# A change to a kernel

A Trainium2 kernel in Tile. Each change is traced through the code before it is run; then its result is given, and at the end why.

## The inputs

From the reference program:

~~~python
D_MODEL = 1024
BATCH = 1
SEQ = 2048
DEPTH = 1
CTX_LEN = 256
GRID_W = 64
HEAD_SIZE = 64
N_HEADS_A = 16
WIDTH_A = N_HEADS_A * HEAD_SIZE
WIDTH_B = D_MODEL
CONV_K = 31
LORA_W = 64
LORA_A = 64
RWKV_COLS = 3 * WIDTH_A + 2 * LORA_W + 2 * LORA_A
IN_COLS = RWKV_COLS + WIDTH_A + 2 * WIDTH_B + WIDTH_B + 2 * D_MODEL
MOD_COLS = 3 * D_MODEL
NORM_EPS = 1e-6
LNX_EPS = 64e-5
LN_EPS = 1e-5
kernel_name = 'bidir_rwkv7_conformer_hybrid_dit'
_first_inputs = setup_inputs
_narrow_inputs = setup_inputs
~~~

The reference program's inputs, by name, type and shape:

~~~text
x: float32 [1, 2048, 1024]
c: float32 [1, 1024]
ctx: float32 [1, 256, 1024]
c_ctx: float32 [1024]
norm_w: float32 [1, 1024]
w_mod: float32 [1, 1024, 3072]
b_mod: float32 [1, 3072]
w_in: float32 [1, 1024, 9472]
mu_shift: float32 [1, 3328]
w0: float32 [1, 2, 1024]
w2: float32 [1, 2, 64, 1024]
a0: float32 [1, 2, 1024]
a2: float32 [1, 2, 64, 1024]
k_k: float32 [1, 1024]
k_a: float32 [1, 1024]
r_k: float32 [1, 16, 64]
lnx_w: float32 [1, 1024]
lnx_b: float32 [1, 1024]
conv_w: float32 [1, 31, 1024]
conv_b: float32 [1, 1024]
cln_w: float32 [1, 1024]
cln_b: float32 [1, 1024]
w_proj_a: float32 [1, 1024, 1024]
w_proj_b: float32 [1, 1024, 1024]
w_out: float32 [1, 1024, 1024]
final_norm_w: float32 [1024]
~~~

## The kernel

This version passes the check below. Parts that the changes do not touch are left out, as marked.

~~~python
import math
from contextlib import ExitStack
import concourse.bass as bass
import concourse.tile as tile
from concourse import mybir
from concourse._compat import with_exitstack
from concourse.masks import make_identity
F32 = mybir.dt.float32
F16 = mybir.dt.float16
I32 = mybir.dt.int32
AF = mybir.ActivationFunctionType
ALU = mybir.AluOpType
PSUM = bass.MemoryType.PSUM
DRAM = bass.MemoryType.DRAM
P = 128
NK = 8
D = 1024
TC = 256
TL = 2048
T = TC + TL
L = 64
NCH = T // L
NPAIR = 8
LAM = -math.exp(-0.5)
GRID_W = 64
CONV_K = 31
HALO = CONV_K // 2
LNX_EPS = 64e-5
LN_EPS = 1e-5
NORM_EPS = 1e-6
SEGS = [(0, 256)] + [(TC + 512 * i, 512) for i in range(4)]
C_MU, C_W0, C_A0, C_KK, C_KA, C_RK, C_LW, C_LB, C_CB, C_CLW, C_CLB, C_NW, C_BM, C_CW = (
    0, 26, 42, 58, 66, 74, 82, 90, 98, 106, 114, 122, 130, 154)
NPP = 154 + 31 * 8
NEARLY = 12
NCV = 2
WB2 = 3
NSUB = 4
FSI = ()
FEND = 0.82
NWB = 6
@with_exitstack
def kernel_body(ctx, tc, x, xT, cc, pp, w_in, w_mod, w_lora, w_pa, w_pb, w_out, fnw, bmg, out):
    nc = tc.nc
    V, S, G, PE = nc.vector, nc.scalar, nc.gpsimd, nc.tensor
    def pool(stk, name, bufs, side="left", psum=False):
        kw = dict(space=PSUM) if psum else dict(side=side)
        return stk.enter_context(tc.tile_pool(name=name, bufs=bufs, reuse_waits="tile", **kw))
    cp = ctx.enter_context(tc.tile_pool(name="cp", bufs=1))
    dr = ctx.enter_context(tc.tile_pool(name="dr", bufs=1, space=DRAM))
    bkD = [dr.tile([P, 2, NCH, 2, L], F32, name=f"bkD{p}") for p in range(NPAIR)]
    arD = [dr.tile([P, 2, NCH, 2, L], F32, name=f"arD{p}") for p in range(NPAIR)]
    vD = [dr.tile([P, 2, T], F32, name=f"vD{p}") for p in range(NPAIR)]
    boD = [dr.tile([P, TL], F32, name=f"boD{p}") for p in range(NPAIR)]
    gaD = [dr.tile([P, TL], F32, name=f"gaD{p}") for p in range(NPAIR)]
    maD = [dr.tile([P, TL], F32, name=f"maD{p}") for p in range(NPAIR)]
    yaD = [dr.tile([P, TL], F32, name=f"yaD{p}") for p in range(NPAIR)]
    mbD = [dr.tile([P, TL], F32, name=f"mbD{p}") for p in range(NPAIR)]
    zcD = [dr.tile([P, TL], F32, name=f"zcD{p}") for p in range(NPAIR)]
    gbD = [dr.tile([P, TL], F32, name=f"gbD{p}") for p in range(NPAIR)]
    mgD = [dr.tile([P, TL], F32, name=f"mgD{p}") for p in range(NPAIR)]
    TA = [dr.tile([P, 2, NCH, 32], F32, name=f"TA{p}") for p in range(NPAIR)]
    TB = [dr.tile([2, 32, 2, NCH, 32], F32, name=f"TB{p}") for p in range(NPAIR)]
    cuD = [[dr.tile([P, 32, 32], F32, name=f"cu{a}{b}") for b in range(2)] for a in range(2)]
    grD = dr.tile([D], F32, name="grD")
    loD = dr.tile([P, 4, T], F16, name="loD")
    ident = cp.tile([P, P], F32, name="ident")
    make_identity(nc, ident)
    ones = cp.tile([P, P], F32, name="ones")
    G.memset(ones, 1.0)
    bones = cp.tile([P, P], F32, name="bones")
# ... lines 72 to 74 left out
    msk = cp.tile([P, 2, P], F32, name="msk")
    G.memset(msk, 1.0)
    for d in range(2):
        for hh in range(2):
            for tt in range(2):
                m = msk[hh * 64:hh * 64 + 64, d, tt * 64:tt * 64 + 64]
                incl = (d == 0 and tt == 1)
                G.affine_select(out=m, in_=m, compare_op=ALU.is_ge, fill=0.0,
                                base=0 if incl else -1, pattern=[[1, 64]], channel_multiplier=-1)
    par = cp.tile([P, NPP], F32, name="par")
    nc.sync.dma_start(par, pp)
    hpar = cp.tile([P, 58], F32, name="hpar")
    V.tensor_scalar(hpar, par[:, 0:58], 0.5, None, op0=ALU.mult)
    omu = cp.tile([P, 26], F32, name="omu")
    V.tensor_scalar(omu, par[:, C_MU:C_MU + 26], -1.0, 1.0, op0=ALU.mult, op1=ALU.add)
    hka = cp.tile([P, 8], F32, name="hka")
    V.tensor_scalar(hka, par[:, C_KA:C_KA + 8], 0.5, None, op0=ALU.mult)
    oka = cp.tile([P, 8], F32, name="oka")
    V.tensor_scalar(oka, hka, -1.0, 1.0, op0=ALU.mult, op1=ALU.add)
    hkk = cp.tile([P, 8], F32, name="hkk")
    V.tensor_scalar(hkk, par[:, C_KK:C_KK + 8], 0.5, None, op0=ALU.mult)
    hcl = cp.tile([P, 16], F32, name="hcl")
    V.tensor_scalar(hcl, par[:, C_CLW:C_CLW + 16], 0.5, None, op0=ALU.mult)
    eps = cp.tile([P, 3], F32, name="eps")
# ... lines 99 to 101 left out
    mk32 = cp.tile([P, 1, 32], F32, name="mk32")
# ... lines 103 to 106 left out
    PL = cp.tile([P, NPAIR, 2, NCH], F32, name="PL")
    mod = cp.tile([P, 16, 2], F32, name="mod")
    modA = cp.tile([P, 8, 2], F32, name="modA")
    smask = cp.tile([P, 4], F32, name="smask")
    G.memset(smask, 1.0)
    i4 = cp.tile([P, P], F32, name="i4")
# ... lines 113 to 115 left out
    smask2 = cp.tile([P, 2], F32, name="smask2")
# ... lines 117 to 120 left out
    def pow2(pool, src, n):
        f = pool.tile([P, n], F32, name="p2f", bufs=2)
        V.tensor_scalar(f, src, 1e-30, 1e30, op0=ALU.max, op1=ALU.min)
        t = pool.tile([P, n], I32, name="p2t", bufs=2)
        V.tensor_scalar(t, f.bitcast(I32), 1, None, op0=ALU.logical_shift_right)
        V.tensor_scalar(t, t, 0x1FC00000, None, op0=ALU.add)
        V.tensor_scalar(t, t, 0x7F800000, None, op0=ALU.bitwise_and)
        t2 = pool.tile([P, n], I32, name="p2x", bufs=2)
        V.tensor_scalar(t2, t, 0x7F800000, None, op0=ALU.bitwise_xor)
        sc = pool.tile([P, 2 * n], F32, name="p2s", bufs=8)
        V.tensor_scalar(sc[:, 0:n], t2.bitcast(F32), 2.0 ** 13, None, op0=ALU.mult)
        V.tensor_scalar(sc[:, n:2 * n], t.bitcast(F32), 2.0 ** -14, None, op0=ALU.mult)
        return sc
    def load_w1(src, wp, wbufs):
        wf = wp.tile([P, NK, P], F32, name="wf", bufs=1)
        nc.sync.dma_start(wf, src)
        ss = wp.tile([P, 1], F32, name="wss", bufs=2)
        if wp is wp1:
            jk = wp.tile([P, NK, P], F16, name="wjk", bufs=1)
        else:
            jk = fp.tile([P, NK, P], F16, name="wjk", tag="f5", bufs=4)
        S.activation(jk, wf, AF.Square, accum_out=ss)
        return wf, wbufs, ss
    def load_w2(st, wp, pspool, tag):
        wf, wbufs, ss = st
        hi = wp.tile([P, NK, P], F16, name="whi", bufs=wbufs)
        lo = wp.tile([P, NK, P], F16, name="wlo", bufs=wbufs)
        pf = pspool.tile([P, 512], F32, name="pf2", tag=tag)
        PE.matmul(pf[:, 0:1], ones, ss, start=True, stop=True)
        sc = pow2(wp, pf[:, 0:1], 1)
        S.activation(hi, wf, AF.Copy, scale=sc[:, 0:1])
        V.scalar_tensor_tensor(lo, wf, sc[:, 0:1], hi, op0=ALU.mult, op1=ALU.subtract)
        return hi, lo, sc[:, 1:2]
    def load_w(src, wp, pspool, tag, wbufs):
        return load_w2(load_w1(src, wp, wbufs), wp, pspool, tag)
    def mm3(ps, whi, wlo, xhi, xlo):
        for k in range(NK):
            PE.matmul(ps, whi[:, k, :], xhi(k), start=(k == 0), stop=False)
            PE.matmul(ps, whi[:, k, :], xlo(k), start=False, stop=False)
            PE.matmul(ps, wlo[:, k, :], xhi(k), start=False, stop=(k == NK - 1))
    sh_ = ctx.enter_context(ExitStack())
    hp = pool(sh_, "hp", 1)
    hH = hp.tile([P, NK, TL], F16, name="hH")
    hL = hp.tile([P, NK, TL], F16, name="hL")
    cs = cp.tile([P, NK, 2], F32, name="cs")
    hsc = cp.tile([P, 2], F32, name="hsc")
    lsc = cp.tile([P, 5], F32, name="lsc")
    s1 = ctx.enter_context(ExitStack())
    hc = pool(s1, "hc", 1, "right")
    hHc = hc.tile([P, NK, TC], F16, name="hHc")
    hLc = hc.tile([P, NK, TC], F16, name="hLc")
    wp1 = pool(s1, "wp1", 1)
    p1 = pool(s1, "p1", 1)
    psg = pool(s1, "psg", 3, psum=True)
    psk = pool(s1, "psk", 1, psum=True)
    s0 = ctx.enter_context(ExitStack())
    p0 = pool(s0, "p0", 2)
    ps0 = pool(s0, "ps0", 2, psum=True)
    nc.sync.dma_start(cs, cc)
    ct0 = p0.tile([P, NK, 2], F32, name="ct0", bufs=1)
    S.activation(ct0, cs, AF.Tanh, scale=0.5)
    V.scalar_tensor_tensor(ct0, ct0, 1.0, cs, op0=ALU.add, op1=ALU.mult)
    V.tensor_scalar(cs, ct0, 0.5, None, op0=ALU.mult)
    xts, rss = {}, {}
    def load_x(si):
        t0, w = SEGS[si]
        xts[si] = p0.tile([P, NK, 512], F32, name="xt", tag="xt", bufs=2)
        for k in range(0, NK, 4):
            nc.sync.dma_start(xts[si][:, k:k + 4, :w], xT[:, k:k + 4, t0:t0 + w])
    def stats(si):
        t0, w = SEGS[si]
        pq = ps0.tile([P, 512], F32, name="pq")
        for k in range(NK):
            sq = p0.tile([P, 512], F32, name="sq", tag="sx", bufs=3)
            S.activation(sq[:, :w], xts[si][:, k, :w], AF.Square)
            PE.matmul(pq[:, :w], ones, sq[:, :w], start=(k == 0), stop=(k == NK - 1))
        rs = p0.tile([P, 512], F32, name="rs")
        S.activation(rs[:, :w], pq[:, :w], AF.Ln, scale=1.0 / D, bias=eps[:, 0:1])
        S.activation(rs[:, :w], rs[:, :w], AF.Exp, scale=-0.5)
        rss[si] = rs
    def make_h(si):
        t0, w = SEGS[si]
        j = 1 if si == 0 else 0
        xt, rs = xts.pop(si), rss.pop(si)
        dh = hHc if si == 0 else hH[:, :, t0 - TC:t0 - TC + w]
        dl = hLc if si == 0 else hL[:, :, t0 - TC:t0 - TC + w]
        for k in range(NK):
            xs = p0.tile([P, 512], F32, name="xs", tag="sx", bufs=3)
            V.scalar_tensor_tensor(xs[:, :w], xt[:, k, :w], mA[:, k, j:j + 1], rs[:, :w], op0=ALU.mult, op1=ALU.mult)
            S.activation(dh[:, k, :], xs[:, :w], AF.Identity, bias=mS[:, k, j:j + 1])
            V.scalar_tensor_tensor(dl[:, k, :], xs[:, :w], mS[:, k, j:j + 1], dh[:, k, :], op0=ALU.add, op1=ALU.subtract)
    load_x(0)
    pmo = ps0.tile([P, 32], F32, name="pmo", bufs=1)
    for nb in range(4):
        pm = ps0.tile([2, 512], F32, name="pm", tag="pq")
        for k2 in range(4):
            wm = p0.tile([P, 2, 512], F32, name="wm", bufs=2)
# ... lines 218 to 220 left out
        mrow = p0.tile([2, 512], F32, name="mrow", tag="sx", bufs=3)
# ... lines 222 to 232 left out
    hb = p0.tile([P, NK, 2], F32, name="hb", bufs=1)
    hs_ = p0.tile([P, 3], F32, name="hs_", bufs=1)
    S.activation(hb, modA, AF.Square, scale=46.0, accum_out=hs_[:, 0:1])
    S.activation(hb, mod[:, 0:8, :], AF.Square, scale=1.5, accum_out=hs_[:, 1:2])
    V.tensor_tensor(hs_[:, 2:3], hs_[:, 0:1], hs_[:, 1:2], op=ALU.add)
    pq = ps0.tile([P, 512], F32, name="pq")
    PE.matmul(pq[:, 0:1], ones, hs_[:, 2:3], start=True, stop=True)
    V.tensor_copy(hsc, pow2(p0, pq[:, 0:1], 1))
    mA = p0.tile([P, NK, 2], F32, name="mA", bufs=1)
    mS = p0.tile([P, NK, 2], F32, name="mS", bufs=1)
# ... lines 243 to 245 left out
    def load_gate(nb):
        wg = p0.tile([P, NK, 512], F32, name="xt", tag="xt", bufs=2)
        for k in range(0, NK, 4):
            nc.sync.dma_start(wg[:, k:k + 4, :], w_mod[nb, :, k:k + 4, :])
        gws.append(wg)
    def gate_row():
        for nb in range(2):
            pm = ps0.tile([2, 512], F32, name="pm", tag="pq")
            for k in range(NK):
                PE.matmul(pm, cs[:, k, :], gws[nb][:, k, :], start=(k == 0), stop=(k == 7))
            gsl = slice(nb * 512, nb * 512 + 512)
            mrow = p0.tile([2, 512], F32, name="mrow", tag="sx", bufs=3)
            V.tensor_copy(mrow, pm)
            brow = p0.tile([2, 512], F32, name="brow", tag="sx", bufs=3)
            nc.sync.dma_start(brow[0:1, :], bmg[gsl].unsqueeze(0))
            V.tensor_tensor(mrow[0:1, :], mrow[0:1, :], brow[0:1, :], op=ALU.add)
            nc.sync.dma_start(grD[gsl].unsqueeze(0), mrow[0:1, :])
    def gemm(wt, t0, w, pool, tag):
        ps = pool.tile([P, 512], F32, name="pg", tag=tag)
        if t0 == 0:
            mm3(ps[:, :w], wt[0], wt[1], lambda k: hHc[:, k, :], lambda k: hLc[:, k, :])
        else:
            mm3(ps[:, :w], wt[0], wt[1], lambda k: hH[:, k, t0 - TC:t0 - TC + w], lambda k: hL[:, k, t0 - TC:t0 - TC + w])
        return ps[:, :w]
    def gemm_parts(wt, t0, ps, nsub):
        o = t0 - TC
        for k in range(NK):
            PE.matmul(ps, wt[0][:, k, :], hH[:, k, o:o + 512], start=(k == 0), stop=False)
            PE.matmul(ps, wt[0][:, k, :], hL[:, k, o:o + 512], start=False, stop=False)
            PE.matmul(ps, wt[1][:, k, :], hH[:, k, o:o + 512], start=False, stop=(k == NK - 1))
            if (k + 1) % (NK // nsub) == 0 and k < NK - 1:
                yield
    def unscale(wt, f, pool, bufs=8):
        un = pool.tile([P, 1], F32, name="un", bufs=bufs)
        V.tensor_scalar(un, wt[2], hsc[:, 1:2], f, op0=ALU.mult, op1=ALU.mult)
        return un
    smk = p1.tile([P, 8, L + 1], F16, name="smk")
    G.memset(smk, 1.0)
    G.memset(smk[:, :, L:L + 1], 0.0)
    smb = p1.tile([P, 8, L + 1], F16, name="smb")
    G.memset(smb, 1.0)
    G.memset(smb[:, :, 0:1], 0.0)
    def tt():
        return pt.tile([P, 8, L + 1], F32, name="tt", tag="t", bufs=8)
    def t5():
        return tt().rearrange("p c l -> p (c l)")[:, 0:512]
    def load_cols(cts):
        ws = []
        for ct in cts:
            wt = load_w(w_in[ct], wp1, psk, "k", NWB)
            un = unscale(wt, 1.0, wp1)
            um = wp1.tile([P, 1], F32, name="um", bufs=8)
            V.tensor_tensor(um, un, omu[:, ct:ct + 1], op=ALU.mult)
            ws.append((wt, un, um, ct))
        return ws
    def project(ws, raws, si):
        t0, w = SEGS[si]
        raw = p1.tile([P, 3, 512], F32, name="raw", tag="raw", bufs=2)
        Ms = []
        for a, (wt, un, um, ct) in enumerate(ws):
            pg = gemm(wt, t0, w, psg, "pg")
            S.activation(raw[:, a, :w], pg, AF.Copy, scale=un)
            M = p1.tile([P, 512], F32, name="M", tag="M", bufs=8)
            S.activation(M[:, :w], pg, AF.Copy, scale=um)
            Ms.append(M)
        ed = p1.tile([P, 3, 64], F32, name="ed", bufs=2)
        if 1 <= si <= 3:
            G.tensor_copy(ed[:, :len(ws), :], raw[:, :len(ws), w - 64:w])
        raws[si] = (raw, Ms, ed)
    def mix(ws, raws, si):
        t0, w = SEGS[si]
        n = len(ws)
        raw, Ms, _ = raws[si]
        sh = p1.tile([P, 3, 512], F32, name="sh", tag="sh", bufs=1)
        if si == 0:
            G.memset(sh[:, :n, 0:1], 0.0)
            G.memset(sh[:, :n, w - 1:w], 0.0)
            nc.sync.dma_start(sh[0::2, :n, 1:w], raw[0::2, :n, 0:w - 1])
            nc.sync.dma_start(sh[1::2, :n, 0:w - 1], raw[1::2, :n, 1:w])
        else:
            e0, e1 = (64 if si == 1 else 1), (64 if si == 4 else 1)
            G.memset(sh[:, :n, 0:e0], 0.0)
            G.memset(sh[:, :n, w - e1:w], 0.0)
            nc.sync.dma_start(sh[0::4, :n, 1:w], raw[0::4, :n, 0:w - 1])
            nc.sync.dma_start(sh[1::4, :n, 0:w - 1], raw[1::4, :n, 1:w])
            nc.sync.dma_start(sh[2::4, :n, 64:w], raw[2::4, :n, 0:w - 64])
            nc.sync.dma_start(sh[3::4, :n, 0:w - 64], raw[3::4, :n, 64:w])
            if si > 1:
                nc.sync.dma_start(sh[2::4, :n, 0:64], raws[si - 1][2][2::4, :n, :])
            if si < 4:
                nc.sync.dma_start(sh[3::4, :n, w - 64:w], raws[si + 1][0][3::4, :n, 0:64])
            s4 = sh[:, :n, :].rearrange("p a (r w) -> p a r w", w=GRID_W)
            V.tensor_scalar(s4[:, :, :, 0], s4[:, :, :, 0], smask[:, 0:1], None, op0=ALU.mult)
            V.tensor_scalar(s4[:, :, :, GRID_W - 1], s4[:, :, :, GRID_W - 1], smask[:, 1:2], None, op0=ALU.mult)
        for a, (wt, un, um, ct) in enumerate(ws):
            V.scalar_tensor_tensor(Ms[a][:, :w], sh[:, a, :w], par[:, C_MU + ct:C_MU + ct + 1], Ms[a][:, :w], op0=ALU.mult, op1=ALU.add)
        return Ms
    def use_lora(si, Ms):
        t0, w = SEGS[si]
        S.activation(Ms[0][:, :w], Ms[0][:, :w], AF.Tanh)
        lx = p0.tile([P, 2, 2, 512], F16, name="lx", bufs=1)
        ss = p0.tile([P, 1], F32, name="lss", bufs=2)
        S.activation(lx[:, 0, 0, :w], Ms[1][:, :w], AF.Square, accum_out=ss)
        pf = psk.tile([P, 512], F32, name="pfl", tag="k")
        PE.matmul(pf[:, 0:1], ones, ss, start=True, stop=True)
        sc = pow2(p0, pf[:, 0:1], 1)
        V.tensor_scalar(lsc[:, si:si + 1], sc[:, 1:2], 0.5, None, op0=ALU.mult)
        for i, f in ((0, 2.0 ** 13), (1, sc[:, 0:1])):
            S.activation(lx[:, i, 0, :w], Ms[i][:, :w], AF.Copy, scale=f)
            V.scalar_tensor_tensor(lx[:, i, 1, :w], Ms[i][:, :w], f, lx[:, i, 0, :w], op0=ALU.mult, op1=ALU.subtract)
        for d in range(2):
            for part in range(2):
                nc.sync.dma_start(loD[part * 64:part * 64 + 64, d::2, t0:t0 + w], lx[d * 64:d * 64 + 64, :, part, :w])
    def new_units():
        Asb = pt.tile([P, 32, 32], F32, name="Asb", bufs=1)
        A21 = pt.tile([P, 32, 32], F32, name="A21", bufs=1)
        return Asb, A21
    later = []
    def invert(Asb, A21, stores):
        AU = pt.tile([P, 32, 32], F32, name="AU", tag="AU", bufs=1)
        V.transpose(AU.rearrange("p s t -> p t s"), Asb.rearrange("p u t -> p t u"))
        X = pt.tile([P, 32, 32], F32, name="X", bufs=1)
        G.memset(X, 0.0)
        G.memset(X.rearrange("p s t -> p (s t)")[:, ::33], 1.0)
        tmp = pt.tile([P, 256], F32, name="tmp", bufs=1)
# ... lines 371 to 376 left out
        DF = pt.tile([P, 32, 32], F32, name="DF", tag="AU", bufs=1)
        V.transpose(DF.rearrange("p u s -> p s u"), X)
        later.append(lambda: invert2(Asb, A21, DF, stores))
    def invert2(Asb, A21, DF, stores):
        for half in range(2):
            us = slice(16 * half, 16 * half + 16)
            pf = psF.tile([P, 16, 32], F32, name="pf")
# ... lines 384 to 387 left out
            for h in range(2):
                b1 = h * 64 + 32
                S.activation(DF[b1:b1 + 32, us, :], pf[b1:b1 + 32], AF.Copy)
            pf = psF.tile([P, 16, 32], F32, name="pf")
            for u in range(16):
# ... lines 393 to 395 left out
            for h in range(2):
                b0 = h * 64
                S.activation(A21[b0:b0 + 32, us, :], pf[b0:b0 + 32], AF.Copy)
        for (p, d, c0, n, u0) in stores:
            nc.sync.dma_start(TA[p][:, d, c0:c0 + n, :], Asb[:, u0:u0 + n, :])
            for h in range(2):
                nc.sync.dma_start(TB[p][h, :, d, c0:c0 + n, :], A21[h * 64:h * 64 + 32, u0:u0 + n, :])
    def products(si, p, t0, w, kM, rM, kkh, w2a2, units, ubase):
# ... lines 404 to 407 left out
        lt = pt.tile([P, 4, 512], F16, name="lt", bufs=1)
        nc.sync.dma_start(lt[:, :, :w], loD[:, :, t0:t0 + w])
        wlh, wll, uw, wsc = w2a2
        ua = pt.tile([P, 1], F32, name="ua", bufs=2)
        V.tensor_tensor(ua, wsc, lsc[:, SEGS.index((t0, w)):SEGS.index((t0, w)) + 1], op=ALU.mult)
        def lora(ps, q):
            PE.matmul(ps, wlh[:, q, :], lt[:, q, :w], start=True, stop=False)
            PE.matmul(ps, wll[0:64, q, :], lt[0:64, q, :w], start=False, stop=True)
        Asb, A21 = units
        sgs, Eis, tas, kds, bks, ars = [], [], [], [], [], []
        for d in range(2):
            ca = d * 8 + p
            pw = psw.tile([P, 512], F32, name="pw")
# ... lines 421 to 423 left out
            sg = tt()
            o = 0 if d == 0 else 1
            G.memset(sg[:, :n, (L if d == 0 else 0):(L + 1 if d == 0 else 1)], 0.0)
            V.tensor_scalar(sg[:, :n, o:o + L], c3(tw[:, :w]), 0.5, 0.5, op0=ALU.mult, op1=ALU.add)
            if d == 0:
                V.tensor_tensor_scan(f2(sg)[:, ::-1], f2(smk)[:, ::-1], f2(sg)[:, ::-1], 0.0, op0=ALU.mult, op1=ALU.add)
            else:
                V.tensor_tensor_scan(f2(sg), f2(smb), f2(sg), 0.0, op0=ALU.mult, op1=ALU.add)
            sgs.append(sg)
        for d in range(2):
            ca = d * 8 + p
            pa = psw.tile([P, 512], F32, name="pa", tag="pw")
            lora(pa[:, :w], 2 + d)
            ta = t5()
            S.activation(ta[:, :w], pa[:, :w], AF.Tanh, scale=ua, bias=hpar[:, C_A0 + ca:C_A0 + ca + 1])
            tas.append(ta)
            kd = t5()
            S.activation(kd[:, :w], ta[:, :w], AF.Identity, scale=hka[:, p:p + 1], bias=oka[:, p:p + 1])
            V.tensor_tensor(c3(kd[:, :w]), c3(kd[:, :w]), kv, op=ALU.mult)
            kds.append(kd)
            V.scalar_tensor_tensor(c3(ta[:, :w]), c3(ta[:, :w]), 1.0, kk, op0=ALU.add, op1=ALU.mult)
        for d in range(2):
# ... lines 446 to 449 left out
            if d == 0:
                c0 = t0 // L
                V.tensor_copy(PL[:, p, 0, c0:c0 + n], E[:, :n, 0])
                Eb, Ea, Er = E[:, :n, 1:L + 1], Ei[:, :n, 0:L], Ei[:, :n, 1:L + 1]
            else:
                c0 = 0 if t0 == 0 else 4 + (T - (t0 + w)) // L
                V.tensor_copy(PL[:, p, 1, c0:c0 + n][:, ::-1], E[:, :n, L])
                Eb, Ea, Er = E[:, :n, 0:L], Ei[:, :n, 1:L + 1], Ei[:, :n, 1:L + 1]
            bk = pt.tile([P, 8, 2, L], F32, name="bk")
            ar = pt.tile([P, 8, 2, L], F32, name="ar")
            if d == 0:
                o4 = lambda t_, i: t_[:, :n, i, :]
            else:
                o4 = lambda t_, i: t_[:, :n, i, :][:, ::-1, ::-1]
            V.scalar_tensor_tensor(o4(ar, 0), kk, -2.0, Ea, op0=ALU.mult, op1=ALU.mult)
            V.tensor_tensor(o4(bk, 0), c3(ta[:, :w]), Eb, op=ALU.mult)
            u0 = ubase[d]
            if tail:
                fillpe(2)
            elif d == 0 and p > 0:
                fillpe()
            elif d == 1 and p > 0 and si in FSI:
                fillpe()
            pA = psA.tile([P, 8, 64], F32, name="pA")
            for c in range(n):
# ... lines 475 to 479 left out
            for h in range(2):
                S.activation(A21[h * 64:h * 64 + 32, u0:u0 + n, :], pA[h * 64:h * 64 + 32, :n, 32:64], AF.Copy)
            V.tensor_tensor(o4(bk, 1), c3(kd[:, :w]), Eb, op=ALU.mult)
            V.tensor_tensor(o4(ar, 1), rv_, Er, op=ALU.mult)
            nc.sync.dma_start(bkD[p][:, d, c0:c0 + n], bk[:, :n])
            nc.sync.dma_start(arD[p][:, d, c0:c0 + n], ar[:, :n])
            if d == 0 and t0 > 0:
                V.scalar_tensor_tensor(kd, rM, par[:, C_RK + p:C_RK + p + 1], kd, op0=ALU.mult, op1=ALU.mult)
                pb = psk.tile([P, 512], F32, name="pb", tag="k")
                PE.matmul(pb, bones, kd, start=True, stop=True)
                bo = t5()
                S.activation(bo, pb, AF.Copy)
                nc.sync.dma_start(boD[p][:, t0 - TC:t0 - TC + w], bo)
    cstores = []
    cur = {}
    def use_pair(p, si, Ms):
        t0, w = SEGS[si]
        if si == 0:
            wlf = t5().rearrange("p (q c) -> p q c", q=4)
            nc.sync.dma_start(wlf, w_lora[p])
            wlh = pt.tile([P, 4, P], F16, name="wlh", bufs=1)
            wll = pt.tile([P, 4, P], F16, name="wll", bufs=1)
            ss = pt.tile([P, 1], F32, name="wlss", bufs=1)
            S.activation(wlh, wlf, AF.Square, accum_out=ss)
            pf = psk.tile([P, 512], F32, name="pfw", tag="k")
            PE.matmul(pf[:, 0:1], ones, ss, start=True, stop=True)
            sc = pow2(pt, pf[:, 0:1], 1)
            S.activation(wlh, wlf, AF.Copy, scale=sc[:, 0:1])
            V.scalar_tensor_tensor(wll, wlf, sc[:, 0:1], wlh, op0=ALU.mult, op1=ALU.subtract)
            uw = pt.tile([P, 2], F32, name="uw", bufs=1)
# ... lines 510 to 512 left out
        w2a2 = cur["w"]
        kM, rM, vM = Ms
        sq, ri = t5(), t5()
        S.activation(sq[:, :w], kM[:, :w], AF.Square, scale=par[:, C_KK + p:C_KK + p + 1])
        if tail:
            fillpe(2)
        pk = psk.tile([P, 512], F32, name="pk", tag="k")
        PE.matmul(pk[:, :w], bones, sq[:, :w], start=True, stop=True)
        V.tensor_scalar(ri[:, :w], pk[:, :w], 1e-24, None, op0=ALU.max)
        S.activation(ri[:, :w], ri[:, :w], AF.Ln)
        S.activation(ri[:, :w], ri[:, :w], AF.Exp, scale=-0.5)
        kkh = sq
        V.scalar_tensor_tensor(kkh[:, :w], kM[:, :w], hkk[:, p:p + 1], ri[:, :w], op0=ALU.mult, op1=ALU.mult)
        nc.sync.dma_start(vD[p][:, 0, t0:t0 + w], vM[:, :w])
        vr = t5()
        S.activation(vr[:, 0:w][:, ::-1], vM[:, :w], AF.Copy)
        r0 = 0 if t0 == 0 else TC + (T - (t0 + w))
        nc.sync.dma_start(vD[p][:, 1, r0:r0 + w], vr[:, :w])
        if si == 0:
            un = new_units()
            products(si, p, t0, w, kM, rM, kkh, w2a2, un, (0, 4))
            u0 = 8 * (p % 4)
            cA, cB = cuD[p // 4]
            nc.sync.dma_start(cA[:, u0:u0 + 8, :], un[0][:, 0:8, :])
            for h in range(2):
                hq = slice(h * 64, h * 64 + 32)
                nc.sync.dma_start(cB[hq, u0:u0 + 8, :], un[1][hq, 0:8, :])
            cstores.extend((p, d, 0, 4, u0 + 4 * d) for d in range(2))
            if p % 4 == 3:
                un = new_units()
                nc.sync.dma_start(un[0], cA)
                for h in range(2):
                    hq = slice(h * 64, h * 64 + 32)
                    nc.sync.dma_start(un[1][hq], cB[hq])
                invert(*un, list(cstores))
                cstores.clear()
            return
        if si % 2 == 1:
            cur["u"] = new_units()
        products(si, p, t0, w, kM, rM, kkh, w2a2, cur["u"], (0, 24) if si % 2 == 1 else (8, 16))
        if si % 2 == 0:
            b = si // 2 - 1
            invert(*cur["u"], [(p, 0, 4 + 16 * b, 16, 0), (p, 1, 4 + 16 * (1 - b), 16, 16)])
    gdst = dict(ga=(26, gaD), ma=(58, maD), gb=(50, gbD), mb=(66, mbD))
    def gate_unit(nm, ct, wt, un, i, psp, tag, tile, nsub=1):
        dst = gdst[nm][1]
        pg = psp.tile([P, 512], F32, name="pg", tag=tag)
        yield from gemm_parts(wt, TC + 512 * i, pg, nsub)
        tg = tile()
        S.activation(tg, pg, AF.Tanh, scale=un)
        if nm[0] == "g":
            gs = tile()
            S.activation(gs, pg, AF.Copy, scale=un)
            V.scalar_tensor_tensor(tg, tg, 1.0, gs, op0=ALU.add, op1=ALU.mult)
        else:
            V.tensor_scalar(tg, tg, 0.5, 0.5, op0=ALU.mult, op1=ALU.add)
        nc.sync.dma_start(dst[ct][:, 512 * i:512 * (i + 1)], tg)
    gates = [(nm, ct) for ct in range(NK) for nm in ("ga", "ma", "gb", "mb")]
    early, gates = gates[:NEARLY], gates[NEARLY:]
    def early_gen():
        nxt = None
        for n, (nm, ct) in enumerate(early):
            wt = load_w2(nxt or load_w1(w_in[gdst[nm][0] + ct], wp1, NWB), wp1, psk, "k")
            un = unscale(wt, 0.5, wp1)
            nxt = None
            yield
            for i in range(4):
                for _ in gate_unit(nm, ct, wt, un, i, psg, "pg", t5):
                    pass
                if i == (0 if tail else 3):
                    nxt = load_w1(w_in[gdst[early[n + 1][0]][0] + early[n + 1][1]], wp1, NWB) if n + 1 < len(early) else None
                yield
    pfill = early_gen()
    tail = []
    def fillpe(n=1):
        for _ in range(n):
            next(pfill, None)
    jobs = [((24, 25), use_lora)]
    for p in range(NPAIR):
        jobs.append(((8 + p, p, 16 + p), lambda si, Ms, p=p: use_pair(p, si, Ms)))
    ws_next = load_cols(jobs[0][0])
    pend = []
    for j, (cts, use) in enumerate(jobs):
        ws, raws = ws_next, {}
        for si in range(5):
            if j == 0:
                if si >= 2:
                    load_x(si)
                    stats(si)
                if si == 4:
                    load_gate(4)
                make_h(si)
                if si == 4:
                    load_gate(5)
            project(ws, raws, si)
            while later:
                later.pop(0)()
            while pend:
                f, r_, w_, i_ = pend.pop(0)
                f(i_, mix(w_, r_, i_))
            if si == 2 and j + 1 < len(jobs):
                ws_next = load_cols(jobs[j + 1][0])
            if si == 0:
                pend.append((use, raws, ws, 0))
            elif si >= 2:
                pend.append((use, raws, ws, si - 1))
        pend.append((use, raws, ws, 4))
        if j == 0:
            for f, r_, w_, i_ in pend:
# ... lines 622 to 628 left out
            psF = pool(s1, "psF", 1, psum=True)
    tail.append(1)
    while later:
        fillpe(2)
        later.pop(0)()
    for f, r_, w_, i_ in pend:
        f(i_, mix(w_, r_, i_))
        while later:
            fillpe(3)
            later.pop(0)()
    for _ in pfill:
        pass
    s1.close()
    NSTEP = NPAIR * 9
# ... lines 643 to 652 left out
    NTT = 3
    Tt = [b1.tile([P, 2, 2, 4, 2, 32], F32, name=f"Tt{i}") for i in range(NTT)]
    for t in Tt:
        G.memset(t, 0.0)
    Sb = [[b1.tile([P, P], F32, name=f"Sb{d}{i}") for i in range(2)] for d in range(2)]
# ... lines 658 to 661 left out
    def prep(g):
        p, s = divmod(g, 9)
        ks = slice(4 * s, 4 * s + 4)
        bk = bp.tile([P, 2, 4, P], F32, name="bk")
        nc.sync.dma_start(bk, bkD[p][:, :, ks].rearrange("p d c i l -> p d c (i l)"))
        ar = bp.tile([P, 2, 4, P], F32, name="ar")
        nc.sync.dma_start(ar, arD[p][:, :, ks].rearrange("p d c i l -> p d c (i l)"))
        vv = bp.tile([P, 2, 256], F32, name="vv")
# ... lines 670 to 678 left out
        sc = bp.tile([P, 2, 4, 2, P], F32, name="sc")
        BK = bp.tile([P, 2, 4, P], F32, name="BK")
        UV = bp.tile([P, 2, 4, P], F32, name="UV")
        G.memset(UV[0:64], 0.0)
        yield
        for d in range(2):
            pb = pC.tile([P, 4, P], F32, name="pbk", tag="pC")
            for c in range(4):
                PE.transpose(pb[:, c, :], bk[:, d, c, :], ident)
            S.activation(BK[:, d], pb, AF.Copy)
            yield
            pv = pC.tile([P, 4, P], F32, name="pvt", tag="pC")
            for c in range(4):
                PE.matmul(pv[64:128, c, :], vv[:, d, c * 64:c * 64 + 64], ident, start=True, stop=True)
            S.activation(UV[64:128, d], pv[64:128], AF.Copy)
            yield
            ps = [pC.tile([P, 4, P], F32, name="psc", tag="pC") for _ in range(2)]
# ... lines 696 to 705 left out
    def readout(p, i):
        y = ys.pop(i)
        sl = slice(512 * i, 512 * (i + 1))
        bo = bp.tile([P, 512], F32, name="bo", bufs=1)
        nc.sync.dma_start(bo, boD[p][:, sl])
        vn = bp.tile([P, 512], F32, name="vn", bufs=1)
        nc.sync.dma_start(vn, vD[p][:, 0, TC + 512 * i:TC + 512 * (i + 1)])
        ga = bp.tile([P, 512], F32, name="ga", bufs=1)
        nc.sync.dma_start(ga, gaD[p][:, sl])
        pm = pC.tile([P, 512], F32, name="pm", tag="pC")
        PE.matmul(pm, bones, y, start=True, stop=True)
        V.scalar_tensor_tensor(y, pm, -1.0 / 64, y, op0=ALU.mult, op1=ALU.add)
        sq = bp.tile([P, 512], F32, name="sqy", bufs=1)
        S.activation(sq, y, AF.Square)
        pv = pC.tile([P, 512], F32, name="pv", tag="pC")
        PE.matmul(pv, bones, sq, start=True, stop=True)
        S.activation(sq, pv, AF.Ln, scale=1.0 / 64, bias=eps[:, 2:3])
        S.activation(sq, sq, AF.Exp, scale=-0.5)
        V.tensor_tensor(y, y, sq, op=ALU.mult)
        S.activation(y, y, AF.Identity, scale=par[:, C_LW + p:C_LW + p + 1], bias=par[:, C_LB + p:C_LB + p + 1])
        V.tensor_tensor(bo, bo, vn, op=ALU.mult)
        V.tensor_tensor(y, y, bo, op=ALU.add)
        V.tensor_tensor(y, y, ga, op=ALU.mult)
        nc.sync.dma_start(yaD[p][:, sl], y)
    H2 = [slice(0, 64), slice(64, 128)]
    def chunk(p, k, e, t):
# ... lines 732 to 734 left out
        for d in range(2):
            px[d] = pX.tile([P, 192], F32, name="px")
            for hs in H2:
                PE.matmul(px[d][hs, 0:64], ar[:, d, c, 0:64], Sb[d][k % 2][:, hs], start=True, stop=True)
            for h, hs in enumerate(H2):
                PE.matmul(px[d][hs, 0:64], sc[:, d, c, h, 0:64], UV[:, d, c, hs], start=False, stop=True, skip_group_check=True)
        tick()
        for d in range(2):
            xs[d] = bp.tile([P, 64], F32, name="xs", bufs=4)
            S.activation(xs[d], px[d][:, 0:64], AF.Copy)
        for d in range(2):
            for h in range(2):
# ... lines 747 to 750 left out
        for d in range(2):
            psy[d] = pS.tile([P, P], F32, name="psy")
        if k < NCH - 1:
            for d in range(2):
                for hs in H2:
                    PE.matmul(psy[d][hs, 0:64], BK[:, d, c, hs], UV[:, d, c, hs], start=True, stop=True)
                pre = bp.tile([P, P], F32, name="pre", bufs=4)
# ... lines 758 to 762 left out
        if k >= 4:
            for d in range(2):
                py = psy[d][:, 64:128]
                for hs in H2:
                    PE.matmul(py[hs, :], Sb[d][k % 2][:, hs], ar[:, d, c, 64:128], start=True, stop=True)
                for h, hs in enumerate(H2):
                    PE.matmul(py[hs, :], UV[:, d, c, hs], sc[:, d, c, h, 64:128], start=False, stop=True, skip_group_check=True)
                cl = k - 4 if d == 0 else 35 - k
                i, cc_ = divmod(cl, 8)
                if k < 20:
                    if i not in ys:
                        ys[i] = bp.tile([P, 512], F32, name="y", tag="y", bufs=6)
                    S.activation(ys[i][:, cc_ * 64:cc_ * 64 + 64], py if d == 0 else py[:, ::-1], AF.Copy)
                else:
                    yd = ys[i][:, cc_ * 64:cc_ * 64 + 64]
                    V.tensor_tensor(yd, py if d == 0 else py[:, ::-1], yd, op=ALU.add)
    def f5():
        return fp.tile([P, 512], F32, name="f5", tag="f5", bufs=4)
    def conv_gen(ct, z, cw):
        for i in range(4):
            acc = fp.tile([P, 512], F32, name="acc")
            S.activation(acc, z[:, 512 * i:512 * i + 512], AF.Identity, scale=cw[:, 0:1], bias=par[:, C_CB + ct:C_CB + ct + 1])
            for k in range(1, CONV_K):
                V.scalar_tensor_tensor(acc, z[:, k + 512 * i:k + 512 * i + 512], cw[:, k:k + 1], acc, op0=ALU.mult, op1=ALU.add)
                yield
            nc.sync.dma_start(zcD[ct][:, 512 * i:512 * i + 512], acc)
    def glu_tile(ct, wu, wg):
        unu = unscale(wu, 0.5, wp2)
        cw = fp.tile([P, CONV_K], F32, name="cw")
        V.tensor_scalar(cw, par[:, C_CW + CONV_K * ct:C_CW + CONV_K * (ct + 1)], unu, None, op0=ALU.mult)
        ung = unscale(wg, 0.5, wp2)
        z = fp.tile([P, TL + 2 * HALO], F32, name="z", bufs=2)
        G.memset(z[:, 0:HALO], 0.0)
        G.memset(z[:, HALO + TL:], 0.0)
        for i in range(4):
            pg = pG.tile([P, 512], F32, name="pg", tag="pG")
            yield from gemm_parts(wg, TC + 512 * i, pg, NSUB)
            tg = f5()
            S.activation(tg, pg, AF.Tanh, scale=ung)
            yield
            pu = pG.tile([P, 512], F32, name="pg", tag="pG")
            yield from gemm_parts(wu, TC + 512 * i, pu, NSUB)
            V.scalar_tensor_tensor(z[:, HALO + 512 * i:HALO + 512 * (i + 1)], tg, 1.0, pu, op0=ALU.add, op1=ALU.mult)
            yield
        convs.append(conv_gen(ct, z, cw))
    convs = []
    def tile_list():
        for ct in range(NK):
            yield ("wu", ct, w_in[34 + ct])
            yield ("wg", ct, w_in[42 + ct])
            for nm, c2 in gates[(ct * len(gates)) // NK:((ct + 1) * len(gates)) // NK]:
                yield (nm, c2, w_in[gdst[nm][0] + c2])
    def fill_gen():
        tl = list(tile_list())
        w1 = [load_w1(tl[0][2], wp2, WB2)]
        w2 = [load_w2(w1.pop(), wp2, pG, "pG")]
        w1.append(load_w1(tl[1][2], wp2, WB2))
        wu = None
        for n, (nm, ct, src) in enumerate(tl):
            wt = w2.pop(0)
            def ahead():
                if w1:
                    w2.append(load_w2(w1.pop(), wp2, pG, "pG"))
                if n + 2 < len(tl):
                    w1.append(load_w1(tl[n + 2][2], wp2, WB2))
            if nm == "wu":
                wu = wt
                ahead()
                yield
                continue
            un = unscale(wt, 0.5, wp2)
            if nm == "wg":
                u = glu_tile(ct, wu, wt)
            else:
                u = (y for i in range(4) for y in unit4(nm, ct, wt, un, i))
            for m, _ in enumerate(u):
                if m == 3:
                    ahead()
                yield
    def unit4(nm, ct, wt, un, i):
        yield from gate_unit(nm, ct, wt, un, i, pG, "pG", f5, NSUB)
        yield
    def filler():
        for _ in fill_gen():
            for _ in range(NCV):
                if convs and next(convs[0], 1) == 1:
                    convs.pop(0)
            yield
        while convs:
            if next(convs[0], 1) == 1:
                convs.pop(0)
    def load_res(wpool, cw_, src, ct, w):
        wf = cw_.tile([P, NK, P], F32, name="wf", tag="wf")
        nc.sync.dma_start(wf, src[ct])
        ss = cw_.tile([P, 1], F32, name="wss")
        S.activation(w[0][:, ct], wf, AF.Square, accum_out=ss)
        pf = pG.tile([P, 512], F32, name="pfw", tag="pG")
        PE.matmul(pf[:, 0:1], ones, ss, start=True, stop=True)
        sc = pow2(cw_, pf[:, 0:1], 1)
        S.activation(w[0][:, ct], wf, AF.Copy, scale=sc[:, 0:1])
        V.scalar_tensor_tensor(w[1][:, ct], wf, sc[:, 0:1], w[0][:, ct], op0=ALU.mult, op1=ALU.subtract)
        V.tensor_copy(w[2][:, ct:ct + 1], sc[:, 1:2])
    def res_tiles(wpool, nm):
        return (wpool.tile([P, NK, NK, P], F16, name=f"wH{nm}"), wpool.tile([P, NK, NK, P], F16, name=f"wL{nm}"),
                wpool.tile([P, NK], F32, name=f"wU{nm}"))
    def split(xpool, cw_, psp, tag, src, tmp, nb=2):
        ss = cw_.tile([P, NK], F32, name="ss8")
# ... lines 870 to 873 left out
        s1_ = cw_.tile([P, 1], F32, name="s1_")
        V.tensor_reduce(s1_, ss, axis=mybir.AxisListType.X, op=ALU.add)
        pf = psp.tile([P, 512], F32, name="pfs", tag=tag)
        PE.matmul(pf[:, 0:1], ones, s1_, start=True, stop=True)
        sc = pow2(cw_, pf[:, 0:1], 1)
        hi = xpool.tile([P, NK, 512], F16, name="xhi", tag="xhi", bufs=nb)
        lo = xpool.tile([P, NK, 512], F16, name="xlo", tag="xlo", bufs=nb)
        for k in range(NK):
            S.activation(hi[:, k, :], src(k), AF.Copy, scale=sc[:, 0:1])
            V.scalar_tensor_tensor(lo[:, k, :], src(k), sc[:, 0:1], hi[:, k, :], op0=ALU.mult, op1=ALU.subtract)
            if k % 2 == 1:
                yield
        return hi, lo, sc[:, 1:2]
    def proj(w, ct, x3, cw_, psp, tag):
        ps = psp.tile([P, 512], F32, name="pp", tag=tag)
        mm3(ps, w[0][:, ct], w[1][:, ct], lambda k: x3[0][:, k, :], lambda k: x3[1][:, k, :])
        un = cw_.tile([P, 1], F32, name="unp", bufs=4)
        V.tensor_tensor(un, w[2][:, ct:ct + 1], x3[2], op=ALU.mult)
        return ps, un
    def conv_norm(i, q1, tmp, cw_, res):
        sl = slice(512 * i, 512 * (i + 1))
        zc = q1.tile([P, NK, 512], F32, name="zc", bufs=1)
# ... lines 896 to 898 left out
        mu = q1.tile([P, 512], F32, name="muz", bufs=1)
# ... lines 900 to 904 left out
        pm = pG.tile([P, 512], F32, name="pmu", tag="pG")
        PE.matmul(pm, ones, mu, start=True, stop=True)
        S.activation(mu, pm, AF.Copy, scale=1.0 / D)
        qs = q1.tile([P, 512], F32, name="qsz", bufs=1)
        for k in range(NK):
            V.tensor_tensor(zc[:, k, :], zc[:, k, :], mu, op=ALU.subtract)
            if k == 0:
                S.activation(qs, zc[:, k, :], AF.Square)
            else:
                sq = tmp()
                S.activation(sq, zc[:, k, :], AF.Square)
# ... lines 916 to 918 left out
        pv = pG.tile([P, 512], F32, name="pva", tag="pG")
        PE.matmul(pv, ones, qs, start=True, stop=True)
        rs = q1.tile([P, 512], F32, name="rsz", bufs=1)
        S.activation(rs, pv, AF.Ln, scale=1.0 / D, bias=eps[:, 1:2])
        S.activation(rs, rs, AF.Exp, scale=-0.5)
# ... lines 924 to 934 left out
        r = yield from split(q1, cw_, pG, "pG", lambda k: zc[:, k, :], tmp)
        res.append(r)
    def conv_branch():
        with ExitStack() as stk:
# ... lines 939 to 941 left out
            def tmp():
                return cw_.tile([P, 512], F32, name="tc5", tag="tc", bufs=6)
# ... lines 944 to 946 left out
            for ct in range(NK):
# ... lines 948 to 950 left out
                yield
            while next(nrm, 1) is None:
                next(nrm, None)
                yield
            for i in range(4):
                x3 = res.pop(0)
                nrm = conv_norm(i + 1, q1, tmp, cw_, res) if i < 3 else iter(())
                for ct in range(NK):
                    mb = tmp()
# ... lines 960 to 970 left out
        def tmp():
            return cw_.tile([P, 512], F32, name="tc5", tag="tc", bufs=6)
        wa = res_tiles(a0, "a")
        for ct in range(NK):
# ... lines 975 to 981 left out
        for ct in range(NK):
# ... lines 983 to 986 left out
    def mix_split(i):
        ya = c_["a0"].tile([P, NK, 512], F32, name="ya")
        for k in range(NK):
            nc.sync.dma_start(ya[:, k, :], yaD[k][:, 512 * i:512 * (i + 1)])
        yield
        c_["ya"] = yield from split(c_["a0"], c_["cw"], pG, "pG", lambda k: ya[:, k, :], c_["tmp"], 1)
    def mix_proj(i, ct):
        sl = slice(512 * i, 512 * (i + 1))
        if ct == 0:
            c_["mg"] = c_["a0"].tile([P, NK, 512], F32, name="mg")
        ma = c_["tmp"]()
        nc.sync.dma_start(ma, maD[ct][:, sl])
        mb = c_["tmp"]()
        nc.sync.dma_start(mb, mgD[ct][:, sl])
        ps, un = proj(c_["wa"], ct, c_["ya"], c_["cw"], pG, "pG")
        V.scalar_tensor_tensor(ma, ps, un, ma, op0=ALU.mult, op1=ALU.mult)
        V.tensor_tensor(c_["mg"][:, ct, :], mb, ma, op=ALU.add)
    c_ = {}
    ORDER = (1, 2, 0, 3)
    fill = filler()
    NF = (8 * NSUB + 1) * NK + 4 * NSUB * len(gates)
    NEND = int(16 * NSTEP * FEND)
    cnt = dict(done=0, n=0)
    prv = [None]
    def tick():
        cnt["n"] += 1
        if prv[0] is not None:
            next(prv[0], None)
        want = min(cnt["n"] * NF // NEND, NF)
        while cnt["done"] < want:
            next(fill, None)
            cnt["done"] += 1
    cb = None
    for _ in prep(0):
        pass
    for g in range(NSTEP):
        p, s = divmod(g, 9)
        if s == 0:
            for d in range(2):
                V.memset(Sb[d][0], 0.0)
        prv[0] = prep(g + 1) if g + 1 < NSTEP else None
        e = st.pop(g)
        for c in range(4):
            k = 4 * s + c
            chunk(p, k, e, Tt[g % NTT])
            tick()
            if cnt["n"] >= NEND and cb is None:
                for _ in fill:
                    pass
                sf.close()
                sh_.close()
                cb = conv_branch()
            if cb is not None:
                next(cb, None)
            if k == 27:
# ... lines 1042 to 1045 left out
            if k == 35:
                readout(p, 0)
                readout(p, 3)
        if prv[0] is not None:
            for _ in prv[0]:
                pass
# ... lines 1052 to 1057 left out
    fnb = c1.tile([P, D], F32, name="fnb")
    nc.sync.dma_start(fnb, fnw.partition_broadcast(P))
    grow = c1.tile([P, D], F32, name="grow")
    nc.sync.dma_start(grow, grD.partition_broadcast(P))
    wo = []
    def out_weights(nb):
        hs = slice(nb * 512, nb * 512 + 512)
        wof = c1.tile([P, NK, 512], F32, name="wof")
        nc.sync.dma_start(wof, w_out[:, :, hs])
        H = c1.tile([P, NK, 512], F16, name=f"woH{nb}")
        Lo = c1.tile([P, NK, 512], F16, name=f"woL{nb}")
        ss = cw_.tile([P, 1], F32, name="wss")
        yield
        S.activation(H, wof, AF.Square, accum_out=ss)
        yield
        pf = psc.tile([P, 512], F32, name="pfo", tag="pp")
        PE.matmul(pf[:, 0:1], ones, ss, start=True, stop=True)
        sc = c1.tile([P, 2], F32, name=f"wosc{nb}")
        V.tensor_copy(sc, pow2(cw_, pf[:, 0:1], 1))
        for k in range(NK):
            S.activation(H[:, k, :], wof[:, k, :], AF.Copy, scale=sc[:, 0:1])
            V.scalar_tensor_tensor(Lo[:, k, :], wof[:, k, :], sc[:, 0:1], H[:, k, :], op0=ALU.mult, op1=ALU.subtract)
        wo.append((H, Lo, sc))
        yield
    def out_rows(i, m3):
        for tt_ in range(4):
            r0 = 512 * i + 128 * tt_
            ts_ = slice(tt_ * 128, tt_ * 128 + 128)
            xr = c1.tile([P, D], F32, name="xr", bufs=2)
            nc.sync.dma_start(xr, x[r0:r0 + 128, :])
            o = c1.tile([P, D], F32, name="o", bufs=2)
            for nh in range(2):
                hs = slice(nh * 512, nh * 512 + 512)
                H, Lo, sc = wo[nh]
                uo = cw_.tile([P, 1], F32, name="uo")
                V.tensor_tensor(uo, m3[2], sc[:, 1:2], op=ALU.mult)
                po = psc.tile([P, 512], F32, name="po", tag="pp")
# ... lines 1095 to 1100 left out
            s2 = cw_.tile([P, 2], F32, name="s2")
# ... lines 1102 to 1106 left out
    def run(gen):
        try:
            while True:
                next(gen)
        except StopIteration as ex:
            return ex.value
    def both():
        yield from out_weights(0)
        yield from out_weights(1)
    ow = both()
    next(ow)
    for j, i in enumerate(ORDER):
        mg = c_["mg"]
        m3 = run(split(c1, cw_, psc, "pp", lambda k: mg[:, k, :], tmp, 1))
# ... lines 1121 to 1128 left out
_INS = ["x", "xT", "cc", "pp", "w_in", "w_mod", "w_lora", "w_pa", "w_pb", "w_out", "fnw", "bmg"]
def _layout(i):
    import numpy as np
    def cols(a, n):
        return np.asarray(a).reshape(n, 128).T
    def tiles(w, n):
        return np.asarray(w).reshape(8, 128, n, 128).transpose(2, 1, 0, 3)
# ... lines 1136 to 1145 left out
    return {
# ... lines 1147 to 1149 left out
        "pp": pp,
        "w_in": tiles(i["w_in"], 74),
        "w_mod": np.asarray(i["w_mod"]).reshape(8, 128, 6, 512).transpose(2, 1, 0, 3),
        "w_lora": lora,
# ... lines 1154 to 1159 left out
def kernel(**inputs):
# ... lines 1161 to 1166 left out
    for name in _INS:
        a = np.ascontiguousarray(lay[name])
        arrays[f"in_{name}_dram"] = a
        args.append(nc.dram_tensor(f"in_{name}_dram", a.shape, mybir.dt.from_np(a.dtype), kind="ExternalInput").ap())
    args.append(nc.dram_tensor("out_0_dram", (TL, D), F32, kind="ExternalOutput").ap())
# ... lines 1172 to 1176 left out
~~~

## The check

Each version is built for the chip and then run in the instruction-level simulator with its race detector on. The run must end, and the outputs must be finite and agree with the reference within bounds. A version can fail by a data race, a semaphore race, a deadlock, NaN or inf, wrong values, a read of memory that it has not written, or a refusal by the build. The simulator fills memory that was never written with NaN and refuses most reads of bytes that still belong to an earlier tile. Tile gives a tile its slot at its first write; tiles of one tag take their slots in the order in which the code first writes them, while other ready work may be reordered; a deadlock over slots is found when the kernel is built. The race detector takes semaphore waits and drains, with what follows from them, as order. Queue order serves between TensorE's matmuls and transposes, except in the row-tile case below; on another engine it does not order a compute instruction's write after an earlier compute instruction's read, whatever the distance. It also counts as data races, when nothing orders them, two engines on one PSUM bank and 32-partition quadrant, reads included; two matmuls from different row tiles of one tiling mode into one bank and quadrant; and two Pool instructions in which different Q7 cores both read or both write the same 16 partitions, the cores being counted from each operand's start partition. A wait on an engine's compute instruction covers its earlier compute instructions. Most reads of SBUF or PSUM bytes last written under another tensor's name are refused, padding included.

## Change 1, to the kernel above

~~~diff
--- before.py
+++ after.py
@@ -32,13 +32,15 @@
 C_MU, C_W0, C_A0, C_KK, C_KA, C_RK, C_LW, C_LB, C_CB, C_CLW, C_CLB, C_NW, C_BM, C_CW = (
     0, 26, 42, 58, 66, 74, 82, 90, 98, 106, 114, 122, 130, 154)
 NPP = 154 + 31 * 8
-NEARLY = 12
+NEARLY = 20
 NCV = 2
+NCF = 3
 WB2 = 3
 NSUB = 4
-FSI = ()
+FSI = (1, 2, 3, 4)
 FEND = 0.82
 NWB = 6
+NGB = 2
 @with_exitstack
 def kernel_body(ctx, tc, x, xT, cc, pp, w_in, w_mod, w_lora, w_pa, w_pb, w_out, fnw, bmg, out):
     nc = tc.nc
@@ -143,8 +145,9 @@
         return wf, wbufs, ss
     def load_w2(st, wp, pspool, tag):
         wf, wbufs, ss = st
-        hi = wp.tile([P, NK, P], F16, name="whi", bufs=wbufs)
-        lo = wp.tile([P, NK, P], F16, name="wlo", bufs=wbufs)
+        gt = "g" if wp is wp1 and wbufs == NGB else ""
+        hi = wp.tile([P, NK, P], F16, name="whi", tag="whi" + gt, bufs=wbufs)
+        lo = wp.tile([P, NK, P], F16, name="wlo", tag="wlo" + gt, bufs=wbufs)
         pf = pspool.tile([P, 512], F32, name="pf2", tag=tag)
         PE.matmul(pf[:, 0:1], ones, ss, start=True, stop=True)
         sc = pow2(wp, pf[:, 0:1], 1)
@@ -294,28 +297,27 @@
         for ct in cts:
             wt = load_w(w_in[ct], wp1, psk, "k", NWB)
             un = unscale(wt, 1.0, wp1)
-            um = wp1.tile([P, 1], F32, name="um", bufs=8)
-            V.tensor_tensor(um, un, omu[:, ct:ct + 1], op=ALU.mult)
-            ws.append((wt, un, um, ct))
+            ws.append((wt, un, ct))
         return ws
     def project(ws, raws, si):
         t0, w = SEGS[si]
         raw = p1.tile([P, 3, 512], F32, name="raw", tag="raw", bufs=2)
-        Ms = []
-        for a, (wt, un, um, ct) in enumerate(ws):
+        for a, (wt, un, ct) in enumerate(ws):
             pg = gemm(wt, t0, w, psg, "pg")
             S.activation(raw[:, a, :w], pg, AF.Copy, scale=un)
-            M = p1.tile([P, 512], F32, name="M", tag="M", bufs=8)
-            S.activation(M[:, :w], pg, AF.Copy, scale=um)
-            Ms.append(M)
-        ed = p1.tile([P, 3, 64], F32, name="ed", bufs=2)
+        ed = p1.tile([P, 3, 64], F32, name="ed", bufs=1)
         if 1 <= si <= 3:
             G.tensor_copy(ed[:, :len(ws), :], raw[:, :len(ws), w - 64:w])
-        raws[si] = (raw, Ms, ed)
+        raws[si] = (raw, ed)
     def mix(ws, raws, si):
         t0, w = SEGS[si]
         n = len(ws)
-        raw, Ms, _ = raws[si]
+        raw = raws[si][0]
+        Ms = []
+        for a, (wt, un, ct) in enumerate(ws):
+            M = p1.tile([P, 512], F32, name="M", tag="M", bufs=6)
+            S.activation(M[:, :w], raw[:, a, :w], AF.Copy, scale=omu[:, ct:ct + 1])
+            Ms.append(M)
         sh = p1.tile([P, 3, 512], F32, name="sh", tag="sh", bufs=1)
         if si == 0:
             G.memset(sh[:, :n, 0:1], 0.0)
@@ -331,13 +333,13 @@
             nc.sync.dma_start(sh[2::4, :n, 64:w], raw[2::4, :n, 0:w - 64])
             nc.sync.dma_start(sh[3::4, :n, 0:w - 64], raw[3::4, :n, 64:w])
             if si > 1:
-                nc.sync.dma_start(sh[2::4, :n, 0:64], raws[si - 1][2][2::4, :n, :])
+                nc.sync.dma_start(sh[2::4, :n, 0:64], raws[si - 1][1][2::4, :n, :])
             if si < 4:
                 nc.sync.dma_start(sh[3::4, :n, w - 64:w], raws[si + 1][0][3::4, :n, 0:64])
             s4 = sh[:, :n, :].rearrange("p a (r w) -> p a r w", w=GRID_W)
             V.tensor_scalar(s4[:, :, :, 0], s4[:, :, :, 0], smask[:, 0:1], None, op0=ALU.mult)
             V.tensor_scalar(s4[:, :, :, GRID_W - 1], s4[:, :, :, GRID_W - 1], smask[:, 1:2], None, op0=ALU.mult)
-        for a, (wt, un, um, ct) in enumerate(ws):
+        for a, (wt, un, ct) in enumerate(ws):
             V.scalar_tensor_tensor(Ms[a][:, :w], sh[:, a, :w], par[:, C_MU + ct:C_MU + ct + 1], Ms[a][:, :w], op0=ALU.mult, op1=ALU.add)
         return Ms
     def use_lora(si, Ms):
@@ -539,6 +541,7 @@
                 nc.sync.dma_start(cB[hq, u0:u0 + 8, :], un[1][hq, 0:8, :])
             cstores.extend((p, d, 0, 4, u0 + 4 * d) for d in range(2))
             if p % 4 == 3:
+                fillpe(NCF)
                 un = new_units()
                 nc.sync.dma_start(un[0], cA)
                 for h in range(2):
@@ -572,15 +575,15 @@
     def early_gen():
         nxt = None
         for n, (nm, ct) in enumerate(early):
-            wt = load_w2(nxt or load_w1(w_in[gdst[nm][0] + ct], wp1, NWB), wp1, psk, "k")
+            wt = nxt or load_w(w_in[gdst[nm][0] + ct], wp1, psk, "k", NGB)
             un = unscale(wt, 0.5, wp1)
             nxt = None
-            yield
             for i in range(4):
                 for _ in gate_unit(nm, ct, wt, un, i, psg, "pg", t5):
                     pass
-                if i == (0 if tail else 3):
-                    nxt = load_w1(w_in[gdst[early[n + 1][0]][0] + early[n + 1][1]], wp1, NWB) if n + 1 < len(early) else None
+                if i == 1 and n + 1 < len(early):
+                    nm2, ct2 = early[n + 1]
+                    nxt = load_w(w_in[gdst[nm2][0] + ct2], wp1, psk, "k", NGB)
                 yield
     pfill = early_gen()
     tail = []
~~~

### Trace

1. The diff, hunk by hunk.
 - Constants: `NEARLY` 12→20, `FSI` ()→(1, 2, 3, 4), new `NCF = 3` and `NGB = 2`.
 - `load_w2`: tags "whig"/"wlog" (2 slots each) for gate weights in `wp1`; "whi"/"wlo" keep 6.
 - `load_cols`/`project`: `um` removed; M is no longer read from PSUM; `ed` 2→1 slots; the `raws` tuple shrinks.
 - `mix`: M (tag "M", 8→6 slots) is made from `raw` with `omu`; the `ed` index becomes 1.
 - `use_pair`: `fillpe(NCF)` at context inversions.
 - `early_gen`: whole next weight loaded at i == 1; the first yield is gone, so 4 steps per gate.

2. Names and shapes. `load_cols` yields `(wt, un, ct)`, and both loops in `mix` and the one in `project` unpack three. `raws[si] = (raw, ed)`; readers use `raws[si][0]`, `raws[si - 1][1]` and `raws[si + 1][0]`. In `load_w2`, calls from `fill_gen` pass `wp2`, so `wp is wp1` is false and the plain tag is kept. `load_cols` passes 6, not 2. No tag receives two buffer counts.

3. Value of M. Before: pg·(un·omu). Now: (pg·un)·omu, with `raw` in F32. `S.activation(M[:, :w], raw[:, a, :w], AF.Copy, scale=omu[:, ct:ct + 1])` has SBUF input and a [P,1] scale, both legal on ScalarE. `project` writes `raw[:, a, :w]` for every a and the same w, so only written bytes are read. The difference is fp32 rounding.

4. Does moving the M read onto `raw` (2 slots) close a cycle? In iteration 3, `project(3)` comes before `mix(1)`, and raw3 needs raw1's slot. raw1's readers are the ed1 copy, the mix(1) DMAs and M(1). mix(1) needs raw1, raw2 and sh(0)'s release; nothing in it needs raw3 or project(3). M(1) needs the slots two triples back, those of M(4) of the previous pair, freed by a use_pair emitted in iteration 0. So mix(1) is ready work that runs first. Middle trip: raw4 needs raw2 free, through mix(2) and M(2); M(2) needs M(0), finished by use(0) in iteration 1. Last trip: the next job's raw0 needs raw3, through mix(3), which needs raw4, and M(3), which needs M(1), freed by use(1) in iteration 3. Every arrow leads to work that does not depend on the waiter.

5. `ed` with one slot. It is written only for si 1..3. ed2 waits until mix(2) has read ed1 by `sh[2::4, :n, 0:64]`. That DMA needs sh(2)'s slot (mix(1) done) but not raw3. raw4 needs raw2, whose readers include the ed2 copy; that copy needs only mix(2)'s ed1 read. ed3 waits on mix(3)'s ed2 read, which needs sh(3), hence mix(2), hence raw3, already obtainable. The next job's ed1 waits on mix(4), emitted one iteration earlier. `ed` of si 0 and 4 is never read, since the read is guarded by `si > 1` and uses si − 1. The chain ends without a cycle.

6. PSUM tag "pg" (3 slots) with more gate units. project(3)'s three tiles hold all slots until raw3 is granted; step 4 shows that needs only mix(1), not the gate units in use(1), which come later in the tag. No circle.

7. Tag "un" (8 slots), with gates now faster. For p ≥ 1 a pair makes 1 + 4·2 = 9 steps, plus 3 for p = 3 and 7; a gate's `un` is made at steps 1, 5, 9, … . Between load_cols for jobs 4 and 5 fall steps 11..22, with starts at 13, 17, 21: 3 + 3 + 3 = 9 tiles. If slots went strictly in turn, the ninth would wait for project(4) of that job. Steps 23 and 24, before that project, belong to the gate begun at 21 and use its existing `un`, so they release "pg". At step 33, in iteration 3 of job 5, a new `un` could wait likewise; its one unit holds one of three "pg" slots and project(4)'s a = 0 still gets one, freeing the oldest `un`. Closed.

8. Gate weights with 2 slots. The weight for gate n+1 is loaded at i == 1 of gate n; gate n−1 has finished. Two suffice. The 6 "whi" slots hold exactly this and the next job's three. `pf2` in `psk` is read by `pow2` at once, and at each printed `fillpe` no earlier "k" tile awaits a reader.

9. Tag "t" at the new d == 1 fill. Still wanted there are kd, the two E tiles and perhaps a few others (lines 446–449 are left out). The fill takes at most two tiles, `tg` and, for a "g" gate, `gs`, and the later bk and ar operations do not depend on them. The NCF fill follows the end of `products`. No starvation shown.

10. SBUF space, phase with `p0`, in bytes from printed tiles padded to 32: cp 8096; hp 65536; hc 8192; wp1 4096+2048+24576+8192+768 = 39680; p1 12288+12288+768+6144+2112 = 33600; p0 32768+6144+4096+8192+4096+800 = 56096. Sum: 211200. The Trainium skill's SBUF page gives about 208 KiB usable, 212992 bytes. It fits by about 1,600. Net growth of the change is 8192−4096−768−256 = 3072. The later phase has `pt`, whose default buffer count is left out, so its total cannot be formed.

11. DRAM order with 20 early gates: ct 0..4 early, twelve later. `tile_list` gives 1, 2, 1, 2, … per ct; ga5 comes with ct 0, ga6 with ct 3, ga7 with ct 5, each before its readout in code. NF = 33·8 + 16·12 = 456 matches the yields. At two conv steps per yield, z(7) starts about when conv 5 ends (392 against 393); a write waiting there depends on conv steps that do not depend on it. Leftover convs drain in `filler` before `conv_branch`.

12. Engine orders. The M activation follows raw's activations; Tile adds the semaphores that these tile accesses need. M is no longer a second reader of "pg", and Tile's tracked release of "pg" follows raw's read. No manual wait was removed.

13. Weighing. No certain fault was found. The riskiest new access is the late read of `raw` for M under two slots, closed by mix(1) needing nothing of project(3). The remaining doubt is space in the partly hidden `pt` phase. The forecast is a pass.

Verdict before the run: it passes the check (chance of passing: 85 in 100).

### Result

The version passed the check.

## Why change 1 passed

A near version deadlocked:

~~~text
DeadlockException: Deadlock detected!
Tile wf_7752 (needed by I-7753, InstDMACopy from kernel.py::138) is waiting for a slot of tag 'wf' (without tag= or offset=, a tile's tag is its name) of pool 'wp1' (bufs=1); all of that tag's slots are held by wf_7426.
Tile lt_8213 (needed by I-8214, InstDMACopy from kernel.py::411) is waiting for a slot of tag 'lt' (without tag= or offset=, a tile's tag is its name) of pool 'pt' (bufs=1); all of that tag's slots are held by lt_7939.
[cut]
~~~

From that version to this one:

~~~diff
--- before.py
+++ after.py
@@ -33,13 +33,13 @@
     0, 26, 42, 58, 66, 74, 82, 90, 98, 106, 114, 122, 130, 154)
 NPP = 154 + 31 * 8
-NEARLY = 12
+NEARLY = 20
 NCV = 2
-NCF = 4
+NCF = 3
 WB2 = 3
 NSUB = 4
-FSI = ()
+FSI = (1, 2, 3, 4)
 FEND = 0.82
 NWB = 6
-NGB = 1
+NGB = 2
 @with_exitstack
 def kernel_body(ctx, tc, x, xT, cc, pp, w_in, w_mod, w_lora, w_pa, w_pb, w_out, fnw, bmg, out):
@@ -306,5 +306,5 @@
             pg = gemm(wt, t0, w, psg, "pg")
             S.activation(raw[:, a, :w], pg, AF.Copy, scale=un)
-        ed = p1.tile([P, 3, 64], F32, name="ed", bufs=2)
+        ed = p1.tile([P, 3, 64], F32, name="ed", bufs=1)
         if 1 <= si <= 3:
             G.tensor_copy(ed[:, :len(ws), :], raw[:, :len(ws), w - 64:w])
@@ -576,13 +576,13 @@
         nxt = None
         for n, (nm, ct) in enumerate(early):
-            wt = load_w2(nxt or load_w1(w_in[gdst[nm][0] + ct], wp1, NGB), wp1, psk, "k")
+            wt = nxt or load_w(w_in[gdst[nm][0] + ct], wp1, psk, "k", NGB)
             un = unscale(wt, 0.5, wp1)
             nxt = None
-            yield
             for i in range(4):
                 for _ in gate_unit(nm, ct, wt, un, i, psg, "pg", t5):
                     pass
-                if i == (0 if tail else 3):
-                    nxt = load_w1(w_in[gdst[early[n + 1][0]][0] + early[n + 1][1]], wp1, NGB) if n + 1 < len(early) else None
+                if i == 1 and n + 1 < len(early):
+                    nm2, ct2 = early[n + 1]
+                    nxt = load_w(w_in[gdst[nm2][0] + ct2], wp1, psk, "k", NGB)
                 yield
     pfill = early_gen()
~~~

The easiest place to break is tag "wf" in `wp1`: one slot, shared by `load_cols` and the gate weights. The passing line is `nxt = load_w(w_in[gdst[nm2][0] + ct2], wp1, psk, "k", NGB)`. Load and split are emitted in one step, so no other load's "wf" or "k" tile falls between a gate's `wf` and its last reader.

The near version called `load_w1` at i == 3 and `load_w2` one step later. A gate took 5 steps. Pairs 1 and 2 make steps 1 to 10; pair 3's first use makes step 11, and `fillpe(NCF)` with 4 makes 12 to 15. Step 15 loads the next gate's `wf`; `load_cols` then comes before step 16. Its `wf` (likely wf_7752) waits for the gate's (likely wf_7426). The gate's split needs `pf2` in the one-slot tag "k", behind `load_cols`' own `pf2`, which needs its `wf`. That is a cycle. The `lt` line is likely a consequence.

The rule, same-tag first writes in code order, is the check's text; the message shows the held slot. The kernel before the change also split the load, but with 5 steps per gate and per pair `load_cols` fell after steps 1, 6, 11, never between 5 and 6.

On a chip. No chip run of this version is shown, and a pass in the simulator leaves that open.

The trace in hindsight. The forecast was right, but the deciding risk was not examined. Step 8 counted "whi" slots and looked at "k" only at `fillpe`; no step asked whether the one-slot "wf" is held across a yield. Step 13 named the late read of `raw` as the riskiest new access; the near version broke at the gate's `wf` load.

Step 7, "plus 3 for p = 3 and 7", miscounts p = 7: its segments 3 and 4 run under `tail` with 6 steps each, so its uses alone make 1 + 3 + 4 + 12 = 20. Step 11, "392 against 393": a convolution takes 121 calls, so number 5 ends at about 33 + 363 = 396.

Step 10's bytes recount correctly; the pass settles its `pt` doubt and step 9's guess over left-out lines.

To carry over. When a generator's load is interleaved with other loads through a one-slot tag, check whether a tile still awaits its last reader across a yield, and count steps to see whether another first write of that tag lands in the gap.
